# A change to a kernel

A Trainium2 kernel in Tile. Each change is traced through the code before it is run; then its result is given, and at the end why.

## The inputs

From the reference program:

~~~python
D_MODEL = 1024
BATCH = 1
SEQ = 256
DEPTH = 1
D_MIX = D_MODEL
MLSTM_HEADS = 4
MLSTM_DQK = D_MODEL // 16
MLSTM_DV = D_MODEL // 8
GDN_HEADS = 4
GDN_DK = D_MODEL // 8
GDN_DV = D_MODEL // 8
CONV_K = 4
CHUNK = 64
GATE_SOFTCAP = 15.0
ML_QK = MLSTM_HEADS * MLSTM_DQK
ML_V = MLSTM_HEADS * MLSTM_DV
GD_QK = GDN_HEADS * GDN_DK
GD_V = GDN_HEADS * GDN_DV
SPLIT_SIZES = (ML_QK, ML_QK, ML_V, ML_V, MLSTM_HEADS, MLSTM_HEADS,
               GD_QK, GD_QK, GD_V, GD_V, GDN_HEADS, GDN_HEADS)
SPLIT_OFFSETS = tuple(int(o) for o in np.cumsum(SPLIT_SIZES)[:-1])
D_IN_PROJ = int(sum(SPLIT_SIZES))
N_MEM = 256
XA_HEADS = 4
XA_DH = D_MODEL // XA_HEADS
N_EXPERTS = 32
TOP_K = 4
D_EXPERT = D_MODEL
SWIGLU_LIMIT = 7.0
SWIGLU_ALPHA = 1.702
MOE_BLOCK = 256
DEEPNORM_ALPHA = (2.0 * DEPTH) ** 0.25
DEEPNORM_BETA = (8.0 * DEPTH) ** -0.25
LN_EPS = 1e-5
NORM_EPS = 1e-6
kernel_name = 'hybrid_mlstm_gdn_memxattn_moe_deepnorm'
~~~

The reference program's inputs, by name, type and shape:

~~~text
x: float32 [1, 256, 1024]
mem: float32 [1, 256, 1024]
w_in: float32 [1, 1024, 3600]
mlstm_b_i: float32 [1, 4]
mlstm_b_f: float32 [1, 4]
mlstm_norm_w: float32 [1, 512]
gdn_conv_w: float32 [1, 4, 1536]
gdn_a_log: float32 [1, 4]
gdn_dt_bias: float32 [1, 4]
gdn_norm_w: float32 [1, 128]
w_out: float32 [1, 1024, 1024]
ln1_g: float32 [1, 1024]
ln1_b: float32 [1, 1024]
xa_wq: float32 [1, 1024, 1024]
xa_wk: float32 [1, 1024, 1024]
xa_wv: float32 [1, 1024, 1024]
xa_wo: float32 [1, 1024, 1024]
ln2_g: float32 [1, 1024]
ln2_b: float32 [1, 1024]
router_w: float32 [1, 1024, 32]
router_b: float32 [1, 32]
exp_w_gu: float32 [1, 32, 1024, 2048]
exp_b_gu: float32 [1, 32, 2048]
exp_w_down: float32 [1, 32, 1024, 1024]
exp_b_down: float32 [1, 32, 1024]
ln3_g: float32 [1, 1024]
ln3_b: float32 [1, 1024]
~~~

## The kernel

This version passes the check below. Parts that the changes do not touch are left out, as marked.

~~~python
import math
from contextlib import ExitStack
import concourse.bass as bass
import concourse.tile as tile
from concourse import mybir
from concourse.masks import make_identity
from concourse._compat import with_exitstack
F32 = mybir.dt.float32
F32R = mybir.dt.float32r
BF16 = mybir.dt.bfloat16
I32 = mybir.dt.int32
U32 = mybir.dt.uint32
AF = mybir.ActivationFunctionType
ALU = mybir.AluOpType
AX = mybir.AxisListType
P = 128
D = 1024
KT = 8
T = 256
NH = 4
NE = 32
SLOTS = 64
ALPHA = 2.0 ** 0.25
LN_EPS = 1e-5
NORM_EPS = 1e-6
BIG = 1.0e30
OFF = 10000.0
RSQRT_MAGIC = 1597463007.0
C_MLQ, C_MLK, C_MLV, C_MLO = 0, 256, 512, 1024
C_IF, C_GQ, C_GK, C_GV, C_GZ, C_BA = 1536, 1544, 2056, 2568, 3080, 3592
ORDER = "gk0 mv0 gk1 mk0 mq0 gq0 gv0 mo0 mv1 gv1 gz0 gq1 mo1 gz1"
N_WARM3 = 5
RINGS = (6, 3, 6, 5)
WARM = 10
EARLY = 3
SLOTS2 = ("mth", "mtl", "kTh", "kTl", "vmh", "vml")
class Lanes:
    def __init__(self):
        self.now, self.lanes = 0.0, []
    def add(self, gen, delay=0.0):
        self.lanes.append([self.now + delay, gen])
    def run(self, main):
        blocked = None
        while True:
            lane = next((l for l in self.lanes if l[0] <= self.now), None)
            if lane is not None:
                self.step(lane)
            elif blocked is None or blocked():
                blocked = None
                try:
                    got = next(main)
                except StopIteration:
                    return
                if callable(got):
                    blocked = got
                else:
                    self.now += got
            else:
                self.now = min(l[0] for l in self.lanes)
    def step(self, lane):
        try:
            busy, later = next(lane[1])
            self.now += busy
            lane[0] = self.now + later
        except StopIteration:
            self.lanes.remove(lane)
    def drain(self):
        while self.lanes:
            lane = min(self.lanes, key=lambda l: l[0])
            self.now = max(self.now, lane[0])
            self.step(lane)
class Engines:
    def __init__(self, tc):
        self.tc, self.nc, self.ordered = tc, tc.nc, set()
    def __getattr__(self, n):
        e = getattr(self.nc, n)
        return InOrder(self.tc, e) if n in self.ordered else e
class InOrder:
    def __init__(self, tc, eng):
        self.tc, self.eng = tc, eng
    def __getattr__(self, n):
        f = getattr(self.eng, n)
        return lambda *a, **k: self.tc.keep_in_program_order(f(*a, **k))
@with_exitstack
def kernel_body(
    ctx: ExitStack,
    tc: tile.TileContext,
    x, x_t, mem_t, w_in, small, mlstm_norm_w, gdn_norm_w, w_out, ln1_g, ln1_b, xa_wq, xa_wk, xa_wv, xa_wo, ln2_g, ln2_b, ln2_c,
    router_w, router_b, exp_w_gu, exp_b_gu, exp_w_down, exp_b_down, ln3_g, ln3_b,
    out,
    dbg=None,
    n_experts=NE,
    slots=SLOTS,
):
    nc = Engines(tc)
    nc.ordered = {"gpsimd"}
    dbg = dbg or {}
    cst = ctx.enter_context(tc.tile_pool(name="cst", bufs=1, side="left"))
    psp = ctx.enter_context(tc.tile_pool(name="psp", bufs=1, space=bass.MemoryType.PSUM))
    def psum(name):
        return psp.tile([P, 512], F32, tag="tr", name=name, bufs=2)
    def tap(name, ap, sl):
        if name in dbg:
            nc.sync.dma_start(dbg[name][sl], ap)
    ident = cst.tile([P, P], F32, tag="ident", name="ident")
    make_identity(nc, ident)
    rings = [ctx.enter_context(tc.tile_pool(name="ring0", bufs=RINGS[0], side="left"))]
    taken2 = []
    def chunk(name, r=0):
        if r == 2:
            taken2.append(name)
            return at([P, 2048], SLOTS2[(len(taken2) - 1) % 6], name=name)
        return rings[r].tile([P, 2048], F32, tag=f"w{r}", name=name)
    com = ctx.enter_context(tc.tile_pool(name="com", bufs=1, side="left"))
    cw_s = ExitStack()
    cw = cw_s.enter_context(tc.tile_pool(name="cw", bufs=1, side="left"))
    mix_s = ExitStack()
    mix = mix_s.enter_context(tc.tile_pool(name="mix", bufs=1, side="right"))
    def ct(shape, tag, dtype=F32, name=None, bufs=None):
        return com.tile(shape, dtype, tag=tag, name=name or tag, bufs=bufs)
    def wt(shape, tag, dtype=F32, name=None, bufs=None):
        return cw.tile(shape, dtype, tag=tag, name=name or tag, bufs=bufs)
    def ft(shape, tag, dtype=F32, name=None, bufs=None):
        return mix.tile(shape, dtype, tag=tag, name=name or tag, bufs=bufs)
# ... lines 125 to 128 left out
    xs = (ct([P, KT, T], "xth", F32R), ct([P, KT, T], "xtl", F32R))
    xt_in = chunk("xt_in").rearrange("p (k t) -> p k t", k=KT)
    for q in range(4):
        nc.sync.dma_start(xt_in[:, 2 * q:2 * q + 2, :], x_t[q * 256:q * 256 + 256, :].rearrange("(k p) t -> p k t", p=P))
    sml = ft([P, 178], "sml")
    junk0 = ft([P, 1], "junk0")
# ... lines 135 to 146 left out
    class Block:
        def __init__(self, src, c0, name, then=None, rows=None):
            self.src, self.c0, self.name, self.then, self.rows = src, c0, name, then, rows
        def load(self):
            if self.rows is not None:
                self.tv = chunk(self.name).rearrange("p (k c) -> p k c", k=4)
                nc.sync.dma_start(self.tv, self.src[0, self.rows * 512:self.rows * 512 + 512, self.c0:self.c0 + 512]
                                  .rearrange("(k p) c -> p k c", p=P))
                self.parts = [None, None]
                return
            self.tv = chunk(self.name).rearrange("p (k c) -> p k c", k=KT)
            for ks in [slice(k, k + 2) for k in (0, 2, 4, 6)] if self.name == "gk0" else (slice(0, KT),):
                nc.sync.dma_start(self.tv[:, ks, :],
                                  self.src[0, ks.start * P:ks.stop * P, self.c0:self.c0 + 256].rearrange("(k p) c -> p k c", p=P))
            if self.then is not None:
                self.then()
            self.parts = [None, None]
        def split(self, hf):
# ... lines 165 to 167 left out
            hi, lo = both[:, 0], both[:, 1]
            eng = nc.gpsimd if self.name in pool_split and hf == 1 else nc.vector
            for ks in (slice(0, 2), slice(2, 4)) if self.name == "gk0" else (slice(0, 4),):
                src = self.tv[:, hf * 4:hf * 4 + 4][:, ks] if self.rows is None else self.tv[:, :, hf * 256:hf * 256 + 256]
                i = nc.scalar.activation(hi[:, ks], src, AF.Copy)
                j = eng.tensor_sub(lo[:, ks], src, hi[:, ks])
                if self.name == "gk0":
                    pin(i)
# ... lines 176 to 179 left out
    def products(pieces):
# ... lines 181 to 185 left out
        def ahead(i):
            n = blocks.index(pieces[min(i, len(pieces) - 1)]["blk"])
            while loaded[0] < len(blocks) and loaded[0] <= n + RINGS[0] - 2:
                blocks[loaded[0]].load()
                loaded[0] += 1
            while cut[0] < len(pieces) and cut[0] <= i + (2 if i else 1):
                pieces[cut[0]]["blk"].split(pieces[cut[0]]["part"])
                cut[0] += 1
        for n, p in enumerate(pieces):
            blk, hf, fresh = p["blk"], p["hf"], False
            if p["ready"] is not None and not p["ready"]():
                ahead(n - 1)
# ... lines 198 to 204 left out
            for j in p["js"]:
                o = ps[:, j * T:j * T + T]
                js = slice(j * P, j * P + P)
                for k4 in range(4):
                    k = hf * 4 + k4
                    kx = k if blk.rows is None else k4
                    if p["feat"]:
                        a = (wh[:, k4, js], wl[:, k4, js], xh[:, kx, :], xl[:, kx, :])
                    else:
                        a = (xh[:, kx, js], xl[:, kx, js], wh[:, k4, :], wl[:, k4, :])
                    nc.tensor.matmul(o, a[0], a[2], start=fresh, stop=False, skip_group_check=True)
                    fresh = False
                    nc.tensor.matmul(o, a[0], a[3], start=False, stop=False, skip_group_check=True)
                    nc.tensor.matmul(o, a[1], a[2], start=False, stop=(k == KT - 1), skip_group_check=True)
                    if p["fine"]:
                        yield 0.32
# ... lines 221 to 224 left out
    def pp(name):
        return psp.tile([P, 512], F32, tag="pp", name=name, bufs=2)
    def sv(name):
        return psp.tile([P, 512], F32, tag="sv", name=name, bufs=4)
    def transpose_split(src, c, xs, bank=psum, qs=(0, 1), later=0.0):
        for q in qs:
            ps = bank("ps_tr")
            pv = ps.rearrange("p (k t) -> p k t", k=4)
            for i in range(4):
                k = q * 4 + i
                nc.tensor.transpose(pv[:, i, :], src[:, k * P:k * P + P], ident)
            nc.scalar.activation(xs[0][:, q * 4:q * 4 + 4, c * P:c * P + P], pv, AF.Copy)
            nc.vector.tensor_sub(xs[1][:, q * 4:q * 4 + 4, c * P:c * P + P], pv,
                                 xs[0][:, q * 4:q * 4 + 4, c * P:c * P + P])
            yield 0.86, later
    def xs_pair(tag="xt"):
        return (ct([P, KT, T], tag + "h", F32R), ct([P, KT, T], tag + "l", F32R))
    def rsqrt(o, a, t):
        nc.vector.tensor_scalar(t.bitcast(I32), a.bitcast(I32), 1, None, ALU.logical_shift_right)
        nc.vector.tensor_scalar(o.bitcast(I32), t.bitcast(I32), -1.0, RSQRT_MAGIC, ALU.mult, ALU.add)
        for _ in range(3):
            nc.vector.tensor_tensor(t, o, o, ALU.mult)
            nc.vector.scalar_tensor_tensor(t, a, -0.5, t, ALU.mult, ALU.mult)
            nc.vector.scalar_tensor_tensor(o, t, 1.5, o, ALU.add, ALU.mult)
    def rsqrt_from(o, a, s, t):
        nc.vector.reciprocal(o, s)
        nc.vector.tensor_tensor(t, o, o, ALU.mult)
        nc.vector.scalar_tensor_tensor(t, a, -0.5, t, ALU.mult, ALU.mult)
        nc.vector.scalar_tensor_tensor(o, t, 1.5, o, ALU.add, ALU.mult)
    def v4(a):
        return a.rearrange("p (h s) -> p h s", h=NH)
    def bc2(m):
        return m.unsqueeze(1).to_broadcast([P, 2, P])
    def bc4(m):
        return m.unsqueeze(1).to_broadcast([P, NH, P])
    done = set()
    def wait(*flags):
        while not all(f in done for f in flags):
            yield 0.0, 0.4
# ... lines 264 to 290 left out
    RA = ft([64, T], "RA")
    RD = ft([64, T], "RD")
    RB = ft([32, T], "RB")
    RC = ft([64, P], "RC")
# ... lines 295 to 305 left out
    for _ in range(WARM):
# ... lines 307 to 389 left out
    def conv_silu(ps, blk, o):
        y = ft([P, T], "cv_y", bufs=2)
        s = ft([P, T], "cv_s", bufs=2)
        nc.scalar.activation(y, ps, AF.Copy, scale=convw[:, 3, blk:blk + 1])
        for sh in range(1, 4):
            nc.vector.scalar_tensor_tensor(y[:, sh:T], ps[:, 0:T - sh], convw[:, 3 - sh, blk:blk + 1], y[:, sh:T],
                                           ALU.mult, ALU.add)
        nc.scalar.activation(s, y, AF.Tanh)
        nc.vector.scalar_tensor_tensor(o, s, 1.0, y, ALU.add, ALU.mult)
# ... lines 399 to 538 left out
    XY = [(ft([P, 2, 2, P], f"X{c}"), ft([P, 2, 2, P], f"Y{c}")) for c in range(2)]
    def solve_start():
        for c in range(2):
            for t in XY[c]:
                yield 0.0, 2.4
                nc.gpsimd.tensor_copy(t.rearrange("p a r s -> p (a r) s"), bc4(ident))
    def solve(c):
        nn = Nm[c]
        X, Y = XY[c]
        def diag(t, lv, pr=None):
            b = 2 ** lv
            n = P // (2 * b)
            v = t[:, 0, 0, :] if pr is None else t[:, 0, pr, :]
            part = list(v.ap[0])
            return bass.AP(tensor=v.tensor, offset=v.offset,
                           ap=[part, [2 * b, n if pr is not None else 2 * n], [2 * P + b, 2], [1, b]])
        def packed(ps, lv):
            return ps.rearrange("p (m two b) -> p m two b", two=2, b=2 ** lv)
# ... lines 557 to 597 left out
    def um(c, h):
        return XY[c][h % 2][:, 1, h // 2, :]
# ... lines 600 to 604 left out
    pin(nc.scalar.dma_start(mnw, mlstm_norm_w.to_broadcast([P, 512])))
    def head_out(c, po_h, dn, gate, col0, hs, flags):
        k = len(hs)
        ss = ft([P, 4], "ho_s", bufs=2)
# ... lines 609 to 686 left out
    def post_mt(dst, sc, flag):
        def lane(ps):
            nc.scalar.activation(dst.rearrange("p j t -> p (j t)"), ps, AF.Copy, scale=sc)
            yield 0.0, 0.6
            done.add(flag)
        return lane
    def post_mv(j):
        def lane(ps):
            for c in range(2):
                nc.scalar.activation(mv[c][:, 2 * j:2 * j + 2, 0:P],
                                     ps[:, c * T:c * T + T].rearrange("p (h d) -> p h d", h=2), AF.Copy)
            yield 0.0, 0.6
            done.add(f"mv{j}")
        return lane
    def post_mo(j):
        def lane(ps):
            js = slice(j * 256, j * 256 + 256)
            nc.gpsimd.tensor_scalar(mnw[:, js], mnw[:, js], 0.5, None, ALU.mult)
            for c in range(2):
                nc.scalar.activation(og[c][:, js], ps[:, c * T:c * T + T], AF.Tanh, scale=0.5)
                nc.vector.scalar_tensor_tensor(og[c][:, js], og[c][:, js], 1.0, mnw[:, js], ALU.add, ALU.mult)
            yield 0.0, 1.0
            done.add(f"mo{j}")
        return lane
# ... lines 711 to 754 left out
    def mixed_transposed(q, flags):
        for c in range(2):
            yield from wait(*[(f, c) for f in flags])
            if not ms:
                ms.append(rings[0].tile([P, KT, T], F32R, tag="w0", name="msh"))
                ms.append(msl)
            yield from transpose_split(mixed[c], c, ms, qs=(q,))
        yield 0.0, 0.6
        done.add(("mixed", q))
# ... lines 764 to 772 left out
    def piece(blk, hf, xs_, feat, after=(), ready=None, bank=pp, js=(0, 1)):
        jobs.append(dict(blk=blk, hf=hf, part=hf, key=blk, xs=xs_, feat=feat, after=after, ready=ready, bank=bank, js=js,
                         fine=False))
    def job(src, c0, name, xs_, feat, post, ready=None, then=None, bank=pp):
        blk = Block(src, c0, name, then)
        piece(blk, 0, xs_, feat, ready=ready, bank=bank)
        piece(blk, 1, xs_, feat, (post,))
# ... lines 780 to 790 left out
    for i, n in enumerate(ORDER.split()):
        c0, feat, post = of_x[n]
        job(w_in, c0 + int(n[2]) * 256, n, lambda: xs, feat, post,
            then=(lambda: nc.sync.dma_start(x2d, x[0].rearrange("(c p) f -> p c f", p=P))) if i == 7 else None)
    def bcast(src, tag):
        t = ct([P, D], tag)
        pin(nc.scalar.dma_start(t, src.to_broadcast([P, D])))
        return t
    def post_res(j, st, cs=(0, 1)):
        def lane(ps):
            js = slice(j * 256, j * 256 + 256)
            for c in cs:
                nc.vector.scalar_tensor_tensor(x_sb[c][:, js], x_sb[c][:, js], ALPHA, ps[:, c * T:c * T + T], ALU.mult, ALU.add)
                nc.vector.bn_stats(st[:, c, j, :], x_sb[c][:, js])
                done.add(("res", id(st), j, c))
            yield 0.0, 0.7 * len(cs)
        return lane
# ... lines 808 to 837 left out
    rings.append(ctx.enter_context(tc.tile_pool(name="ring1", bufs=RINGS[1], side="right", reuse_waits="tile")))
    rings.append(None)
    att = ctx.enter_context(tc.tile_pool(name="att", bufs=1, side="right", reuse_waits="tile"))
    def at(shape, tag, dtype=F32, name=None, bufs=None):
        return att.tile(shape, dtype, tag=tag, name=name or tag, bufs=bufs)
# ... lines 843 to 848 left out
    slot_of = [1] * RINGS[1] + [0] * EARLY + [2, 2, 2, 2, 0, 2, 2, 0, 0] + [3] * RINGS[3]
    weights, n_loaded, last_load = {}, [0], []
    def gu_src(e, k):
        return exp_w_gu[0, e, k * P:k * P + P, :]
    def prefetch(n):
        while n_loaded[0] < min(n, len(loads)):
            kind, e, i = loads[n_loaded[0]]
            t = chunk(f"{kind}{e}_{i}", slot_of[n_loaded[0] % len(slot_of)])
            n_loaded[0] += 1
            weights[kind, e, i] = t
            if kind == "gu":
                nc.sync.dma_start(t, gu_src(e, i))
            elif e < n_experts - 2:
                nc.sync.dma_start(t.rearrange("p (k f) -> p k f", k=2),
                                  exp_w_down[0, e, i * 256:i * 256 + 256, :].rearrange("(k p) f -> p k f", p=P))
            else:
                tv = t.rearrange("p (o k f) -> p o k f", o=2, k=KT)
                src = exp_w_down[0, e].rearrange("(k p) (o f) -> p o k f", p=P, o=2)[:, :, :, i * P:i * P + P]
                for ks in (slice(0, 4), slice(4, 8)) if (e, i) == (n_experts - 1, 3) else (slice(0, KT),):
                    for o in range(2):
                        last_load[:] = [nc.sync.dma_start(tv[:, o, ks], src[:, o, ks])]
# ... lines 870 to 882 left out
    def x1_transposed():
        for c in range(2):
            yield from wait(("x1", c))
            tap("x1", x_sb[c], slice(c * P, c * P + P))
            if c == 0:
                xs1.extend(xs_pair())
            yield from transpose_split(x_sb[c], c, xs1, later=0.8)
        yield 0.0, 0.6
        done.add("x1t")
    def in_parts(parts, ps):
        nc.scalar.activation(parts[0], ps, AF.Copy)
        nc.vector.tensor_sub(parts[1], ps, parts[0])
    def product_in_parts(o, a, b, start, stop):
        for i, (u, v) in enumerate(((0, 0), (0, 1), (1, 0))):
            nc.tensor.matmul(o, a[u], b[v], start=start and i == 0, stop=stop and i == 2)
    def post_km(j):
        def lane(ps):
            in_parts([a[:, 2 * j:2 * j + 2, :].rearrange("p j t -> p (j t)") for a in kTm], ps)
            yield 0.0, 0.6
            done.add(f"km{j}")
        return lane
    def post_vm(j):
        def lane(ps):
            in_parts([a[:, :, j * 256:j * 256 + 256] for a in vm], ps.rearrange("p (c t) -> p c t", c=2))
            yield 0.0, 0.6
            done.add(f"vm{j}")
        return lane
# ... lines 910 to 971 left out
    def piece_xo(hf, j, c=None):
        js = (0, 1) if c is None else (c,)
        ready = (lambda: all(f"o{h}" in done for h in (2 * hf, 2 * hf + 1)))
        jobs.append(dict(blk=wxo[hf][j // 2], hf=hf, part=j % 2, key=("wxo", j), xs=lambda: oth[hf], feat=False,
                         after=(post_res(j, st2, js),) if hf else (), ready=ready, bank=pp if j < 2 else sv, js=js, fine=True))
# ... lines 977 to 984 left out
        for src, tag in ((ln2_g, "lng"), (ln2_b, "lnb")):
# ... lines 986 to 1003 left out
    rw = at([P, KT, NE], "rw")
# ... lines 1005 to 1009 left out
    iom = at([P, SLOTS], "iom")
    nc.gpsimd.iota(iom, pattern=[[1, SLOTS]], base=int(-OFF), channel_multiplier=0, allow_small_or_imprecise_dtypes=True)
    ioe = at([P, NE], "ioe")
    nc.gpsimd.iota(ioe, pattern=[[1, NE]], base=0, channel_multiplier=0, allow_small_or_imprecise_dtypes=True)
    before = at([P, P], "before")
    ones1 = at([P, 1], "ones1")
    nc.gpsimd.memset(before, 1.0)
    nc.gpsimd.memset(ones1, 1.0)
    nc.gpsimd.affine_select(before, before, pattern=[[1, P]], compare_op=ALU.is_gt, fill=0.0, base=0, channel_multiplier=-1)
    sf = at([P, 2, NE], "sf")
    v8 = at([P, 2, 8], "v8")
    lgs = []
    rank = at([P, 2, NE], "rank")
    def one_hot(name):
        return at([P, 2, T], "pT", name=name, bufs=2)[:, 0].rearrange("p (c j s) -> p c j s", c=2, j=2)
# ... lines 1025 to 1028 left out
    def router_start():
# ... lines 1030 to 1032 left out
        for i in (1, 0):
            g = rw if i == 0 else gb[:, 1].rearrange("p (k e) -> p k e", k=KT)
            nc.gpsimd.tensor_tensor(g, rw, lnc[:, i, :].unsqueeze(2).to_broadcast([P, KT, NE]), ALU.mult)
            nc.vector.tensor_reduce(part[:, i], g.rearrange("p k e -> p e k"), AX.X, ALU.add)
        yield 0.0, 4.0
        ps = sv("ps_lb")
        nc.tensor.matmul(ps[:, 0:2 * NE], ones1.to_broadcast([P, P]), part.rearrange("p i e -> p (i e)"), start=True, stop=True)
        yield 0.2, 0.2
        nc.scalar.activation(sums[:, 0], ps[:, 0:NE], AF.Copy)
        nc.vector.tensor_tensor(sums[:, 1], ps[:, NE:2 * NE], rb, ALU.add)
    def logits(c, j):
        yield from wait(("res", id(st2), j, c))
        if not pl:
            pl.extend([sv("ps_l0"), sv("ps_l1")])
        pt = psum("ps_tr")
        pv = pt[:, 0:2 * P].rearrange("p (i t) -> p i t", i=2)
        for i in range(2):
            nc.tensor.transpose(pv[:, i, :], x_sb[c][:, (2 * j + i) * P:(2 * j + i) * P + P], ident)
        nT = at([P, 2, T], "pr", name="xT", bufs=2)[:, 0].rearrange("p (i t) -> p i t", i=2)
        nc.scalar.activation(nT, pv, AF.Copy)
        yield 0.22, 0.9
        for i in range(2):
            k = 2 * j + i
            nc.tensor.matmul(pl[c][:, 0:NE], nT[:, i, :], rw[:, k, :], start=(n_l[c] == 0), stop=(n_l[c] == KT - 1))
            n_l[c] += 1
        yield 0.43, 0.0
    def norm2(c):
# ... lines 1060 to 1095 left out
        nc.vector.tensor_tensor(eq, ioe.unsqueeze(2).to_broadcast([P, NE, 4]),
                                f8[:, 0:4].unsqueeze(1).to_broadcast([P, NE, 4]), ALU.is_equal)
        nc.vector.tensor_reduce(sf[:, c], eq, AX.X, ALU.add)
        if c == 1:
# ... lines 1100 to 1102 left out
        if c == 1:
            yield from wait(("rank", 0))
        pr_ = sv("ps_r")
        if c == 1:
            nc.tensor.matmul(pr_[:, 0:NE], ones1.to_broadcast([P, P]), sf[:, 0], start=True, stop=False)
        nc.tensor.matmul(pr_[:, 0:NE], before, sf[:, c], start=(c == 0), stop=True)
        yield 0.3, 0.2
        nc.vector.scalar_tensor_tensor(rank[:, c], sf[:, c], -OFF, pr_[:, 0:NE], ALU.mult, ALU.add)
        if not oh0:
            oh0.append(one_hot("oh0"))
        nc.vector.tensor_tensor(oh0[0][:, c], iom.unsqueeze(1).to_broadcast([P, 2, SLOTS]),
                                rank[:, c, 0:2].unsqueeze(2).to_broadcast([P, 2, SLOTS]), ALU.is_equal)
        done.add(("rank", c))
        yield 0.0, 0.5
        while n_l[1] < KT:
            yield 0.0, 0.2
        if not px0:
            px0.extend([psum("ps_x0"), psum("ps_x1")])
        for q in range(2):
            gather_tile(px0[q], c, oh0[0], 4 * q, 4)
            yield 0.86, 0.0
    def keep_warm():
        ps = sv("ps_warm")
        while ("rank", 1) not in done:
            nc.tensor.matmul(ps[:, 0:P], ident, ident, start=True, stop=True)
            yield 0.21, 0.0
    def gather_tile(ps, c, oh, k0, n):
        ohc = oh[:, c].rearrange("p j s -> p (j s)") if len(oh.shape) == 4 else oh[:, c]
        pv = ps.rearrange("p (k s) -> p k s", k=n)
        for k in range(n):
            nc.tensor.matmul(pv[:, k, :], x_sb[c][:, (k0 + k) * P:(k0 + k) * P + P], ohc, start=(c == 0 and k == 0),
                             stop=(c == 1), skip_group_check=True)
    junk = at([P, 1], "junk")
    lanes.add(router_start())
# ... lines 1137 to 1142 left out
    rings.append(ctx.enter_context(tc.tile_pool(name="ring3", bufs=RINGS[3], side="left", reuse_waits="tile")))
    moe = ctx.enter_context(tc.tile_pool(name="moe", bufs=1, side="left"))
    def mt(shape, tag, dtype=F32, name=None, bufs=None):
        return moe.tile(shape, dtype, tag=tag, name=name or tag, bufs=bufs)
    prefetch(len(slot_of))
    nc.ordered = {"gpsimd", "tensor", "scalar"}
    lanes.add(keep_warm())
    lanes.drain()
    nc.ordered = {"gpsimd"}
    biases = ct([P, 2, 512], "lnb", name="biases")
    bgf = biases[:, 0]
    bdn = biases[0:64, 1]
    nc.sync.dma_start(bgf, exp_b_gu[0].rearrange("e (q f) -> (e q) f", f=512))
    for h in range(2):
        nc.sync.dma_start(bdn[h * 32:h * 32 + 32, :], exp_b_down[0, :, h * 512:h * 512 + 512])
    bgh, bgl = (at([P, 512], "pr", F32R, n, bufs=2) for n in ("bgh", "bgl"))
    nc.scalar.activation(bgh, bgf, AF.Copy)
    nc.gpsimd.tensor_sub(bgl, bgf, bgh)
    idal = at([P, P], "before", name="idal")
    nc.gpsimd.tensor_scalar(idal, ident, ALPHA, None, ALU.mult)
    xe_t = []
    def xe_of(b):
        if b == len(xe_t):
            xe_t.append(ct([P, KT, P], ("lng", "lnb")[b], name="xe"))
        return xe_t[b]
    def slots_of(banks, b):
        for q, ps in enumerate(banks):
            nc.scalar.activation(xe_of(b)[:, q * 4:q * 4 + 4, :], ps.rearrange("p (k s) -> p k s", k=4), AF.Copy)
    slots_of(px0, 0)
    G = at([P, 2, 2, NE], "eq", name="G")
    Gh = at([P, 2, NE], "sums", name="Gh")
    def expert_gates():
        ex = lgs[0]
        gs = mt([P, 2, 1], "gs")
        for c in range(2):
            nc.vector.tensor_scalar(ex[:, c], ex[:, c], v8[:, c, 0:1], None, ALU.subtract)
        nc.scalar.activation(ex, ex, AF.Exp)
        nc.vector.tensor_tensor(ex, ex, sf, ALU.mult)
        nc.vector.tensor_reduce(gs, ex, AX.X, ALU.add)
        nc.vector.reciprocal(gs, gs)
        nc.vector.tensor_tensor(G[:, :, 0, :], ex, gs.to_broadcast([P, 2, NE]), ALU.mult)
        nc.vector.tensor_scalar(Gh, G[:, :, 0, :], 0.5, None, ALU.mult)
        nc.vector.tensor_copy(G[:, :, 1, :], G[:, :, 0, :])
    def counts():
        pcn = psum("ps_cn")
        for c in range(2):
            nc.tensor.matmul(pcn[0:1, 0:NE], ones1, sf[:, c], start=(c == 0), stop=(c == 1))
        cnt = mt([1, 1], "cnt")
        cnt_i = mt([1, 1], "cnt_i", I32)
        nc.vector.tensor_reduce(cnt, pcn[0:1, 0:NE], AX.X, ALU.max)
        nc.vector.tensor_copy(cnt_i, cnt)
        return cnt_i
    acc = []
    def gates_transposed():
        pgt = psum("ps_gt")
        for c in range(2):
            nc.tensor.transpose(pgt[0:64, c * P:c * P + P], G[:, c].rearrange("p a e -> p (a e)"), ident)
        GT = at([P, T], "rw", name="GT")
        nc.vector.tensor_copy(GT[0:64], pgt[0:64, 0:T])
        return GT
    def acc_start():
        acc.extend([sv(f"acc{c}{h}") for h in range(2)] for c in range(2))
        for c in range(2):
            for h in range(2):
                pin(nc.tensor.matmul(acc[c][h], GT[h * 32:h * 32 + 32, c * P:c * P + P], bdn[h * 32:h * 32 + 32, :],
                                     start=True, stop=False, skip_group_check=True))
    def acc_residual():
        for c in range(2):
            for h in range(2):
                nc.tensor.matmul(acc[c][h], idal, x_sb[c][:, h * 512:h * 512 + 512], start=False, stop=False,
                                 skip_group_check=True)
    def gather(p, b):
        oh = one_hot("oh")
        for c in range(2):
            for j in range(2):
                nc.vector.tensor_scalar(oh[:, c, j], iom, rank[:, c, 2 * p + j:2 * p + j + 1], None, ALU.is_equal)
        banks = [psum("ps_x0"), psum("ps_x1")]
        for q in range(2):
            for c in range(2):
                gather_tile(banks[q], c, oh, 4 * q, 4)
        slots_of(banks, b)
    def scatter_weights(rk, gh, gp):
        og_ = one_hot("ohg")
        for c in range(2):
            for j in range(2):
                nc.vector.tensor_scalar(og_[:, c, j], iom, rk[c][j], gh[c][j], ALU.is_equal, ALU.mult)
        ps = psum("ps_gp")
        for c in range(2):
            nc.tensor.transpose(ps[:, c * P:c * P + P], og_[:, c].rearrange("p a s -> p (a s)"), ident)
        nc.vector.tensor_copy(gp, ps[:, 0:T])
    def weights_of(es, gp):
        return scatter_weights(*([[a[:, c, e:e + 1] for e in es] for c in range(2)] for a in (rank, Gh)), gp)
    act = []
    def gate_up(sel, xe, w, fills={}, in_order=False):
        pgu = [psp.tile([P, 512], F32, tag="pp", name=n, bufs=2) for n in ("ps_glu", "ps_lin")]
        bs = at([P, 2, T], "pT", F32R, "bs", bufs=2)[:, 0]
        nc.scalar.activation(bs.rearrange("p (q s) -> p q s", q=4), sel.unsqueeze(2).to_broadcast([P, 4, 64]), AF.Copy)
        for k in range(KT):
            for i in range(2):
                for h in range(2):
                    c0 = i * 1024 + h * 512
                    first = nc.tensor.matmul(pgu[i][h * 64:h * 64 + 64, :], xe[:, k, :], w[k][:, c0:c0 + 512],
                                             start=(k == 0), stop=False, skip_group_check=True)
                    if in_order and k == 0:
                        pin(first)
            if k in fills:
                fills[k]()
        for i in range(2):
            for n, bias in enumerate((bgh, bgl)):
                nc.tensor.matmul(pgu[i], bs[:, i * P:i * P + P], bias, start=False, stop=(n == 1), skip_group_check=True)
        if not act:
            ay = ct([P, 2, D], "xtl", name="ay")
            act.extend((ct([P, 4, 512], "xth", name="glu"), ay[:, 0].rearrange("p (j c s) -> p j c s", j=2, c=4),
                        ay[:, 1].rearrange("p (h f) -> p h f", h=2)))
        gl, th, li = (act[0][:, i, :] for i in range(3))
        nc.vector.tensor_scalar(gl, pgu[0], 7.0, None, ALU.min)
        nc.scalar.activation(th, gl, AF.Tanh, scale=0.851)
        nc.vector.tensor_scalar(li, pgu[1], 7.0, -7.0, ALU.min, ALU.max)
        nc.vector.scalar_tensor_tensor(li, li, 1.0, gl, ALU.add, ALU.mult)
        nc.vector.scalar_tensor_tensor(li, th, 1.0, li, ALU.add, ALU.mult)
    def act_transposed(b):
        ps = psum("ps_at")
        pv = ps.rearrange("p (c s) -> p c s", c=4)
        for c in range(4):
            nc.tensor.transpose(pv[:, c, :], act[0][:, 2, c * P:c * P + P], ident)
        nc.scalar.activation(act[1][:, b], pv, AF.Copy)
    def scatter_pair(gps):
        for c in range(2):
            for h in range(2):
                nc.tensor.matmul(acc[c][h], gps[h][:, c * P:c * P + P], act[2][:, h, :], start=False, stop=False,
                                 skip_group_check=True)
    def rows_of(b, h):
        return slice((h ^ b) * 64, (h ^ b) * 64 + 64)
    def down_rows(b, w, y=None):
        py = psum("ps_y")
        for kt in range(KT):
            f, c = kt // 4, kt % 4
            for h in range(2):
                nc.tensor.matmul(py[rows_of(b, h), :], act[1][:, b, c, f * 64:f * 64 + 64],
                                 w[kt // 2][:, (kt % 2) * 1024 + h * 512:(kt % 2) * 1024 + h * 512 + 512],
                                 start=(kt == 0), stop=(kt == KT - 1), skip_group_check=True)
        if y is None:
            nc.vector.tensor_copy(act[2][rows_of(b, 0), 0, :], py[rows_of(b, 0), :])
            nc.scalar.activation(act[2][rows_of(b, 1), 1, :], py[rows_of(b, 1), :], AF.Copy)
        else:
            nc.vector.tensor_copy(y, py)
    def w_of(kind, e, n):
        return [weights[kind, e, i] for i in range(n)]
    def gate_up_of(e, **kw):
        gate_up(ident[:, 4 * e:4 * e + 4], xe_t[e // 2 % 2][:, :, e % 2 * 64:e % 2 * 64 + 64], w_of("gu", e, KT), **kw)
    def rows_of_norm3(i):
        for h in range(2):
            ps = psum("ps_gb3")
            nc.tensor.matmul(ps, ident[0:4, 2 * i + h:2 * i + h + 1].to_broadcast([4, P]), act[0][0:4, 3], start=True, stop=True)
            nc.scalar.activation(gb3[:, i, h * 512:h * 512 + 512], ps, AF.Copy)
    last = n_experts - 1
    n_pairs = n_experts // 2
    def weights_half(p, i):
        if i == 0:
            gp = at([P, 2, T], "qT", name="gp")
            gps[:] = [gp[:, j] for j in range(2)]
        weights_of(((2 * p, 2 * p + 1), (2 * p + 1, 2 * p))[i], gps[i])
    gps = []
    nc.ordered = {"gpsimd", "tensor"}
    for p in range(n_pairs):
        a, b = 2 * p, 2 * p + 1
        final = p == n_pairs - 1
        prefetch(24 * (p + 2) - 2)
        if p == 1:
            for i, src in enumerate((ln3_g, ln3_b)):
                nc.sync.dma_start(act[0][2 * i:2 * i + 2, 3, :], src[0].rearrange("(h f) -> h f", h=2))
        if final:
            nc.ordered = {"gpsimd", "tensor", "vector", "scalar"}
        gate_up_of(a, in_order=p == 0)
        if p == 0:
            expert_gates()
            cnt_i = counts()
            GT = gates_transposed()
            acc_start()
            acc_residual()
            act_transposed(0)
        else:
            down_rows(1, w_of("dn", a - 1, 4))
            act_transposed(0)
            scatter_pair(gps)
        if not final:
            gate_up_of(b)
            gather(p + 1, (p + 1) % 2)
            weights_half(p, 0)
            down_rows(0, w_of("dn", a, 4))
            weights_half(p, 1)
            act_transposed(1)
        else:
            gb3 = rings[0].tile([P, 2, D], F32, tag="w0", name="gb3")
            fills = {}
            for i in range(2):
                fills[2 + i] = lambda i=i: weights_half(p, i)
                fills[4 + i] = lambda i=i: rows_of_norm3(i)
            gate_up_of(b, fills=fills)
    def down_columns(b, i):
        cs = slice(i * P, i * P + P)
        w = weights["dn", last - 1 + b, i].rearrange("p (o k f) -> p o k f", o=2, k=KT)
        rows = [rows_of(b, h) for h in range(2)]
        py = [psum("ps_y"), pp("ps_y")]
        for kt in range(KT):
            f, c = kt // 4, kt % 4
            for h in range(2):
                nc.tensor.matmul(py[h][rows[h], 0:P], act[1][:, b, c, f * 64:f * 64 + 64], w[:, h, kt, :],
                                 start=(kt == 0), stop=(kt == KT - 1), skip_group_check=True)
        nc.vector.tensor_copy(act[2][rows[0], 0, cs], py[0][rows[0], 0:P])
        nc.scalar.activation(act[2][rows[1], 1, cs], py[1][rows[1], 0:P], AF.Copy)
    def scatter_columns(i):
        cs = slice(i * P, i * P + P)
        for h in range(2):
            for c in range(2):
                nc.tensor.matmul(acc[c][h][:, cs], gps[h][:, c * P:c * P + P], act[2][:, h, cs], start=False, stop=(i == 3),
                                 skip_group_check=True)
    def stats_columns(i):
        for h in range(2):
            for c in range(2):
                nc.vector.bn_stats(st3[:, c, i * 2 + h, :], acc[c][h][:, i * P:i * P + P])
    down_columns(0, 0)
    ps = psum("ps_warm")
    for _ in range(N_WARM3):
        nc.tensor.matmul(ps[:, 0:P], ident, ident, start=True, stop=True)
    act_transposed(1)
    down_columns(1, 0)
    down_columns(0, 1)
    scatter_columns(0)
    nc.ordered = {"gpsimd"}
    taken = [slot_of[(n_loaded[0] - 1 - i) % len(slot_of)] for i in range(5)] + [0]
    spare = [r for r in range(4) for _ in range(RINGS[r] - taken.count(r))]
    def w_chunk(src, name, r):
        t = chunk(name, r)
        nc.sync.dma_start(t if len(src.shape) == 2 else t.rearrange("p (k f) -> p k f", k=2), src)
        return t
    with tc.issue_after(last_load[0].ins):
        cnt_v = nc.values_load(cnt_i, min_val=0, max_val=T)
    with tc.If(cnt_v > SLOTS):
        with tc.For_i(0, n_experts) as e:
            wg2 = [w_chunk(exp_w_gu[0, bass.ds(e, 1), k * P:k * P + P, :].rearrange("o p f -> (o p) f"), f"ov_gu{k}", spare[k])
                   for k in range(KT)]
            wd2 = [w_chunk(exp_w_down[0, bass.ds(e, 1), i * 256:i * 256 + 256, :].rearrange("o (k p) f -> p (o k) f", p=P),
                           f"ov_dn{i}", spare[KT + i]) for i in range(4)]
            rk0 = mt([P, 2], "ov_rk0")
            gh0 = mt([P, 2], "ov_gh0")
            bs0 = mt([P, 4], "ov_bs0")
            for c in range(2):
                nc.vector.tensor_copy(rk0[:, c:c + 1], rank[:, c, bass.ds(e, 1)])
                nc.vector.tensor_copy(gh0[:, c:c + 1], Gh[:, c, bass.ds(e, 1)])
            nc.vector.tensor_copy(bs0, ident[:, bass.ds(e * 4, 4)])
            for rnd in range(1, T // SLOTS):
                rk_ = mt([P, 2], "ov_rk")
                nc.vector.tensor_scalar(rk_, rk0, -float(rnd * SLOTS), None, ALU.add)
                ohr = at([P, 2, SLOTS], "before", name="ov_oh")
                ps = psum("ps_x")
                for c in range(2):
                    nc.vector.tensor_scalar(ohr[:, c], iom, rk_[:, c:c + 1], None, ALU.is_equal)
                    gather_tile(ps, c, ohr, 0, KT)
                xe2 = xe_t[n_pairs % 2][:, :, 0:64]
                nc.scalar.activation(xe2, ps.rearrange("p (k s) -> p k s", k=KT), AF.Copy)
                gp2 = at([P, T], "rw", name="ov_gp")
                scatter_weights(*([[a[:, c:c + 1]] * 2 for c in range(2)] for a in (rk_, gh0)), gp2)
                gate_up(bs0, xe2, wg2)
                act_transposed(0)
                y2 = act[0][:, 0, :]
                down_rows(0, wd2, y2)
                for c in range(2):
                    for h in range(2):
                        nc.tensor.matmul(acc[c][h], gp2[h * 64:h * 64 + 64, c * P:c * P + P], y2[h * 64:h * 64 + 64, :],
                                         start=False, stop=False, skip_group_check=True)
    st3 = act[0][:, 0, 0:96].rearrange("p (c n s) -> p c n s", c=2, n=8)
    mv3 = mt([P, 2, 2], "mv3")
    va3, rs3, rt3, nm3, nr3, sd3 = (mt([P, 2, 1], n) for n in ("va3", "rs3", "rt3", "nm3", "nr3", "sd3"))
    nc.ordered = {"gpsimd", "tensor", "vector", "scalar"}
    nc.scalar.activation(junk, eps, AF.Sqrt)
    stats_columns(0)
    for i in range(1, 4):
        if i > 1:
            down_columns(0, i)
            scatter_columns(i - 1)
            stats_columns(i - 1)
        down_columns(1, i)
    scatter_columns(3)
    stats_columns(3)
    for c in range(2):
        nc.vector.bn_aggr(mv3[:, c, :], st3[:, c].rearrange("p a b -> p (a b)"))
    nc.vector.tensor_scalar(nm3, mv3[:, :, 0:1], -1.0, None, ALU.mult)
    nc.vector.tensor_scalar(va3, mv3[:, :, 1:2], LN_EPS, None, ALU.add)
    o3 = ct([P, 2, D], "xth", name="o3")
    hs = [slice(h * 512, h * 512 + 512) for h in range(2)]
    def store(c, h):
        (nc.sync, nc.scalar)[h].dma_start(out[0, c * P:c * P + P, hs[h]], o3[:, c, hs[h]])
    nc.scalar.activation(sd3, mv3[:, :, 1:2], AF.Sqrt, bias=eps)
    for h in range(2):
        nc.scalar.activation(o3[:, 0, hs[h]], acc[0][h], AF.Identity, bias=nm3[:, 0])
        nc.gpsimd.tensor_tensor(o3[:, 0, hs[h]], o3[:, 0, hs[h]], gb3[:, 0, hs[h]], ALU.mult)
    nc.vector.scalar_tensor_tensor(o3[:, 1, hs[0]], acc[1][0], mv3[:, 1, 0:1], gb3[:, 0, hs[0]], ALU.subtract, ALU.mult)
    rsqrt_from(rs3, va3, sd3, rt3)
    nc.vector.tensor_tensor(nr3, nm3, rs3, ALU.mult)
    nc.scalar.activation(o3[:, 1, hs[1]], acc[1][1], AF.Identity, bias=nr3[:, 1], scale=rs3[:, 1])
    nc.vector.scalar_tensor_tensor(o3[:, 1, hs[0]], o3[:, 1, hs[0]], rs3[:, 1], gb3[:, 1, hs[0]], ALU.mult, ALU.add)
    store(1, 0)
# ... lines 1446 to 1452 left out
_INS = ['x', 'x_t', 'mem_t', 'w_in', 'small', 'mlstm_norm_w', 'gdn_norm_w', 'w_out', 'ln1_g', 'ln1_b', 'xa_wq',
        'xa_wk', 'xa_wv', 'xa_wo', 'ln2_g', 'ln2_b', 'ln2_c', 'router_w', 'router_b', 'exp_w_gu', 'exp_b_gu', 'exp_w_down',
        'exp_b_down', 'ln3_g', 'ln3_b']
_OUTS = [((1, 256, 1024), 'float32')]
def _layouts(inputs):
    import numpy as _np
    a = {n: _np.asarray(v) for n, v in inputs.items()}
    w = a["w_in"][0]
# ... lines 1461 to 1471 left out
def kernel(**inputs):
    import numpy as _np
    import concourse.bacc as _bacc
    import concourse.tile as _tile
    from concourse import mybir as _mybir
    from concourse.bass_utils import run_bass_kernel_spmd as _run
    nc = _bacc.Bacc("TRN2", target_bir_lowering=False, num_devices=1)
    arrays, args = {}, []
    for name, a in _layouts(inputs).items():
        arrays[f"in_{name}_dram"] = a
        args.append(nc.dram_tensor(f"in_{name}_dram", a.shape, _mybir.dt.from_np(a.dtype), kind="ExternalInput").ap())
    for i, (shape, dtype) in enumerate(_OUTS):
        dt = _mybir.dt.from_np(_np.dtype(dtype))
        args.append(nc.dram_tensor(f"out_{i}_dram", shape, dt, kind="ExternalOutput").ap())
    with _tile.TileContext(nc) as tc:
        kernel_body(tc, *args)
    r = _run(nc, [arrays], core_ids=[0])
    got = tuple(r.results[0][f"out_{i}_dram"] for i in range(len(_OUTS)))
    return got[0]
~~~

## The check

Each version is built for the chip and then run in the instruction-level simulator with its race detector on. The run must end, and the outputs must be finite and agree with the reference within bounds. A version can fail by a data race, a semaphore race, a deadlock, NaN or inf, wrong values, a read of memory that it has not written, or a refusal by the build. The simulator fills memory that was never written with NaN and refuses most reads of bytes that still belong to an earlier tile. Tile gives a tile its slot at its first write; tiles of one tag take their slots in the order in which the code first writes them, while other ready work may be reordered; a deadlock over slots is found when the kernel is built. The race detector takes semaphore waits and drains, with what follows from them, as order. Queue order serves between TensorE's matmuls and transposes, except in the row-tile case below; on another engine it does not order a compute instruction's write after an earlier compute instruction's read, whatever the distance. It also counts as data races, when nothing orders them, two engines on one PSUM bank and 32-partition quadrant, reads included; two matmuls from different row tiles of one tiling mode into one bank and quadrant; and two Pool instructions in which different Q7 cores both read or both write the same 16 partitions, the cores being counted from each operand's start partition. A wait on an engine's compute instruction covers its earlier compute instructions. Most reads of SBUF or PSUM bytes last written under another tensor's name are refused, padding included.

## Change 1, to the kernel above

~~~diff
--- before.py
+++ after.py
@@ -33,6 +33,7 @@
 RINGS = (6, 3, 6, 5)
 WARM = 10
 EARLY = 3
+OVERFLOW_AT = 11
 SLOTS2 = ("mth", "mtl", "kTh", "kTl", "vmh", "vml")
 class Lanes:
     def __init__(self):
@@ -1238,10 +1239,11 @@
         bs = at([P, 2, T], "pT", F32R, "bs", bufs=2)[:, 0]
         nc.scalar.activation(bs.rearrange("p (q s) -> p q s", q=4), sel.unsqueeze(2).to_broadcast([P, 4, 64]), AF.Copy)
         for k in range(KT):
+            wk = w(k)
             for i in range(2):
                 for h in range(2):
                     c0 = i * 1024 + h * 512
-                    first = nc.tensor.matmul(pgu[i][h * 64:h * 64 + 64, :], xe[:, k, :], w[k][:, c0:c0 + 512],
+                    first = nc.tensor.matmul(pgu[i][h * 64:h * 64 + 64, :], xe[:, k, :], wk[:, c0:c0 + 512],
                                              start=(k == 0), stop=False, skip_group_check=True)
                     if in_order and k == 0:
                         pin(first)
@@ -1277,19 +1279,20 @@
         py = psum("ps_y")
         for kt in range(KT):
             f, c = kt // 4, kt % 4
+            wk = w(kt // 2) if kt % 2 == 0 else wk
             for h in range(2):
                 nc.tensor.matmul(py[rows_of(b, h), :], act[1][:, b, c, f * 64:f * 64 + 64],
-                                 w[kt // 2][:, (kt % 2) * 1024 + h * 512:(kt % 2) * 1024 + h * 512 + 512],
+                                 wk[:, (kt % 2) * 1024 + h * 512:(kt % 2) * 1024 + h * 512 + 512],
                                  start=(kt == 0), stop=(kt == KT - 1), skip_group_check=True)
         if y is None:
             nc.vector.tensor_copy(act[2][rows_of(b, 0), 0, :], py[rows_of(b, 0), :])
             nc.scalar.activation(act[2][rows_of(b, 1), 1, :], py[rows_of(b, 1), :], AF.Copy)
         else:
             nc.vector.tensor_copy(y, py)
-    def w_of(kind, e, n):
-        return [weights[kind, e, i] for i in range(n)]
+    def w_of(kind, e):
+        return lambda i: weights[kind, e, i]
     def gate_up_of(e, **kw):
-        gate_up(ident[:, 4 * e:4 * e + 4], xe_t[e // 2 % 2][:, :, e % 2 * 64:e % 2 * 64 + 64], w_of("gu", e, KT), **kw)
+        gate_up(ident[:, 4 * e:4 * e + 4], xe_t[e // 2 % 2][:, :, e % 2 * 64:e % 2 * 64 + 64], w_of("gu", e), **kw)
     def rows_of_norm3(i):
         for h in range(2):
             ps = psum("ps_gb3")
@@ -1297,6 +1300,45 @@
             nc.scalar.activation(gb3[:, i, h * 512:h * 512 + 512], ps, AF.Copy)
     last = n_experts - 1
     n_pairs = n_experts // 2
+    def overflow(p):
+        spare = [slot_of[(n_loaded[0] + i) % len(slot_of)] for i in range(2)]
+        def w_chunk(src, name, i):
+            t = chunk(name, spare[i % 2])
+            nc.gpsimd.dma_start(t if len(src.shape) == 2 else t.rearrange("p (k f) -> p k f", k=2), src)
+            return t
+        cnt_v = nc.values_load(cnt_i, min_val=0, max_val=T)
+        with tc.If(cnt_v > SLOTS):
+            with tc.For_i(0, n_experts) as e:
+                rk0 = mt([P, 2], "ov_rk0")
+                gh0 = mt([P, 2], "ov_gh0")
+                bs0 = mt([P, 4], "ov_bs0")
+                for c in range(2):
+                    nc.vector.tensor_copy(rk0[:, c:c + 1], rank[:, c, bass.ds(e, 1)])
+                    nc.vector.tensor_copy(gh0[:, c:c + 1], Gh[:, c, bass.ds(e, 1)])
+                nc.vector.tensor_copy(bs0, ident[:, bass.ds(e * 4, 4)])
+                for rnd in range(1, T // SLOTS):
+                    rk_ = mt([P, 2], "ov_rk")
+                    nc.vector.tensor_scalar(rk_, rk0, -float(rnd * SLOTS), None, ALU.add)
+                    ohr = at([P, 2, SLOTS], "before", name="ov_oh")
+                    ps = psum("ps_x")
+                    for c in range(2):
+                        nc.vector.tensor_scalar(ohr[:, c], iom, rk_[:, c:c + 1], None, ALU.is_equal)
+                        gather_tile(ps, c, ohr, 0, KT)
+                    xe2 = xe_t[p % 2][:, :, 0:64]
+                    nc.scalar.activation(xe2, ps.rearrange("p (k s) -> p k s", k=KT), AF.Copy)
+                    gp2 = at([P, T], "rw", name="ov_gp")
+                    scatter_weights(*([[a[:, c:c + 1]] * 2 for c in range(2)] for a in (rk_, gh0)), gp2)
+                    gate_up(bs0, xe2, lambda k: w_chunk(
+                        exp_w_gu[0, bass.ds(e, 1), k * P:k * P + P, :].rearrange("o p f -> (o p) f"), f"ov_gu{k}", k))
+                    act_transposed(0)
+                    y2 = act[0][:, 0, :]
+                    down_rows(0, lambda i: w_chunk(
+                        exp_w_down[0, bass.ds(e, 1), i * 256:i * 256 + 256, :].rearrange("o (k p) f -> p (o k) f", p=P),
+                        f"ov_dn{i}", i), y2)
+                    for c in range(2):
+                        for h in range(2):
+                            nc.tensor.matmul(acc[c][h], gp2[h * 64:h * 64 + 64, c * P:c * P + P], y2[h * 64:h * 64 + 64, :],
+                                             start=False, stop=False, skip_group_check=True)
     def weights_half(p, i):
         if i == 0:
             gp = at([P, 2, T], "qT", name="gp")
@@ -1307,7 +1349,7 @@
     for p in range(n_pairs):
         a, b = 2 * p, 2 * p + 1
         final = p == n_pairs - 1
-        prefetch(24 * (p + 2) - 2)
+        prefetch(24 * (p + 2) - 2 if p != OVERFLOW_AT else 24 * p + 36)
         if p == 1:
             for i, src in enumerate((ln3_g, ln3_b)):
                 nc.sync.dma_start(act[0][2 * i:2 * i + 2, 3, :], src[0].rearrange("(h f) -> h f", h=2))
@@ -1318,20 +1360,24 @@
             expert_gates()
             cnt_i = counts()
             GT = gates_transposed()
-            acc_start()
-            acc_residual()
-            act_transposed(0)
+            gate_up_of(b, fills={1: lambda: act_transposed(0)})
         else:
-            down_rows(1, w_of("dn", a - 1, 4))
+            down_rows(1, w_of("dn", a - 1))
             act_transposed(0)
             scatter_pair(gps)
         if not final:
-            gate_up_of(b)
+            if p:
+                gate_up_of(b)
             gather(p + 1, (p + 1) % 2)
             weights_half(p, 0)
-            down_rows(0, w_of("dn", a, 4))
+            down_rows(0, w_of("dn", a))
             weights_half(p, 1)
             act_transposed(1)
+            if p == 0:
+                acc_start()
+                acc_residual()
+            if p == OVERFLOW_AT:
+                overflow(p)
         else:
             gb3 = rings[0].tile([P, 2, D], F32, tag="w0", name="gb3")
             fills = {}
@@ -1369,48 +1415,6 @@
     down_columns(1, 0)
     down_columns(0, 1)
     scatter_columns(0)
-    nc.ordered = {"gpsimd"}
-    taken = [slot_of[(n_loaded[0] - 1 - i) % len(slot_of)] for i in range(5)] + [0]
-    spare = [r for r in range(4) for _ in range(RINGS[r] - taken.count(r))]
-    def w_chunk(src, name, r):
-        t = chunk(name, r)
-        nc.sync.dma_start(t if len(src.shape) == 2 else t.rearrange("p (k f) -> p k f", k=2), src)
-        return t
-    with tc.issue_after(last_load[0].ins):
-        cnt_v = nc.values_load(cnt_i, min_val=0, max_val=T)
-    with tc.If(cnt_v > SLOTS):
-        with tc.For_i(0, n_experts) as e:
-            wg2 = [w_chunk(exp_w_gu[0, bass.ds(e, 1), k * P:k * P + P, :].rearrange("o p f -> (o p) f"), f"ov_gu{k}", spare[k])
-                   for k in range(KT)]
-            wd2 = [w_chunk(exp_w_down[0, bass.ds(e, 1), i * 256:i * 256 + 256, :].rearrange("o (k p) f -> p (o k) f", p=P),
-                           f"ov_dn{i}", spare[KT + i]) for i in range(4)]
-            rk0 = mt([P, 2], "ov_rk0")
-            gh0 = mt([P, 2], "ov_gh0")
-            bs0 = mt([P, 4], "ov_bs0")
-            for c in range(2):
-                nc.vector.tensor_copy(rk0[:, c:c + 1], rank[:, c, bass.ds(e, 1)])
-                nc.vector.tensor_copy(gh0[:, c:c + 1], Gh[:, c, bass.ds(e, 1)])
-            nc.vector.tensor_copy(bs0, ident[:, bass.ds(e * 4, 4)])
-            for rnd in range(1, T // SLOTS):
-                rk_ = mt([P, 2], "ov_rk")
-                nc.vector.tensor_scalar(rk_, rk0, -float(rnd * SLOTS), None, ALU.add)
-                ohr = at([P, 2, SLOTS], "before", name="ov_oh")
-                ps = psum("ps_x")
-                for c in range(2):
-                    nc.vector.tensor_scalar(ohr[:, c], iom, rk_[:, c:c + 1], None, ALU.is_equal)
-                    gather_tile(ps, c, ohr, 0, KT)
-                xe2 = xe_t[n_pairs % 2][:, :, 0:64]
-                nc.scalar.activation(xe2, ps.rearrange("p (k s) -> p k s", k=KT), AF.Copy)
-                gp2 = at([P, T], "rw", name="ov_gp")
-                scatter_weights(*([[a[:, c:c + 1]] * 2 for c in range(2)] for a in (rk_, gh0)), gp2)
-                gate_up(bs0, xe2, wg2)
-                act_transposed(0)
-                y2 = act[0][:, 0, :]
-                down_rows(0, wd2, y2)
-                for c in range(2):
-                    for h in range(2):
-                        nc.tensor.matmul(acc[c][h], gp2[h * 64:h * 64 + 64, c * P:c * P + P], y2[h * 64:h * 64 + 64, :],
-                                         start=False, stop=False, skip_group_check=True)
     st3 = act[0][:, 0, 0:96].rearrange("p (c n s) -> p c n s", c=2, n=8)
     mv3 = mt([P, 2, 2], "mv3")
     va3, rs3, rt3, nm3, nr3, sd3 = (mt([P, 2, 1], n) for n in ("va3", "rs3", "rt3", "nm3", "nr3", "sd3"))
~~~

### Trace

1. Hunks in order.
- `OVERFLOW_AT = 11` is added.
- `gate_up` and `down_rows` take `w` as a callable; `wk = w(k)` and `wk = w(kt // 2)` on even `kt`.
- `w_of` returns a lambda into `weights`.
- `overflow(p)` holds the old `tc.If` block. It now uses two spare ring entries, loads weights by `nc.gpsimd.dma_start` in every round, and uses `xe_t[p % 2]`. The `issue_after` is gone.
- `prefetch` at p = 11 stops at `24 * p + 36`.
- At p = 0, `gate_up_of(b)` moves up with `fills={1: lambda: act_transposed(0)}`; `acc_start` and `acc_residual` move to the end of the trip.
- `overflow(11)` is called at the end of trip 11.
- The tail block is removed, with its `nc.ordered = {"gpsimd"}`.

2. Callables. In `down_rows`, kt = 0 is even, so `wk` is bound before its first use; kt = 1 reuses `w(0)` at column 1024, and kt = 7 reuses `w(3)`. These are the tiles of the old `w[kt // 2]`.

3. Ring length. `slot_of` has 3 + 3 + 9 + 5 = 20 entries: ring 1 at positions 0-2, ring 0 at 3, 4, 5, 10, 13, 14, ring 2 at 6-9, 11, 12, ring 3 at 15-19. The counts 6, 3, 6, 5 match `RINGS`. A pair has 2 × (8 + 4) = 24 loads. The order of `loads` is left out.

4. Prefetch counts. p = 10 gives 286, p = 11 gives 300 in place of 310, p = 12 gives 334. Are the keys needed by p = 12 present? `prefetch(334)` runs at the head of that trip, before `gate_up_of(24)`, and pair 12 ends at load 311. Trip 11 needs only loads below 288.

5. Are the spare slots free at the `If`? `n_loaded[0]` = 300, 300 % 20 = 0, so `spare = [1, 1]`. Ring 1 holds loads 280, 281, 282. After trip 11 the unread weights are dn23 (4 chunks) and loads 288-299. If the loads follow the order of use (gu a, dn a-1, gu b, dn a), gu23 spans 272-279, dn22 280-283 and dn23 comes after 283. In any order that keeps the last-used dn23 last among loads below 300's first 288 or later, 280-282 have been read by `down_rows(0, w_of("dn", a))` or earlier. With 18 of 20 live, `+ 36` leaves room; the exact order is unseen, so no slot deadlock follows from the printed lines.

6. Ring use inside the block. Each round takes 12 tiles of tag `w1` through 3 slots. Tile k is read by the four matmuls of step k only, and these come before `w(k + 1)` in program order. No cycle forms. The DMA is a plain fp32 DRAM to SBUF copy from GpSimd with a dynamic offset; the Trainium skill, "DMA: Bandwidth & Descriptors", ties only transpose to SP and ACT.

7. Buffers borrowed by the block at p = 11. `xe_t[1]` held pair 11, whose last reader `gate_up_of(23)` is earlier; `gather(12, 0)` wrote `xe_t[0]`, untouched, and `gather(13, 1)` later rewrites `xe_t[1]` whole. `act_transposed(0)` writes `act[1][:, 0]`, already read by `down_rows(0, dn22)`; `act[1][:, 1]`, needed by `down_rows(1, dn23)`, stays. `down_rows(0, ..., y2)` writes `act[0][:, 0]`, not `act[2]`, so the half rows of expert 22 survive. `gps` has tag `qT`, not taken by the block. `act[0][:, 3]` with the ln3 rows is not written. Tags `before` (`idal`) and `rw` (`GT`) were last read in trip 0. The accumulating matmuls into `acc` have `start=False` after `acc_start` in trip 0.

8. Trip 0, new order. `gate_up_of(0)` ends with `li = act[0][:, 2]` written on VectorE. In `gate_up_of(1)` the fill after k = 1 transposes `act[0][:, 2]`; this gate's own write of `li` is traced later, so the read sees expert 0 and Tile orders the overwrite after it. Expert 1's `li` is read by `act_transposed(1)`.

9. PSUM `pp` in trip 0, with `tensor` kept in program order. `pgu` of expert 1 needs the two `pp` slots, released by `tensor_scalar(gl, pgu[0], ...)` and `tensor_scalar(li, pgu[1], ...)`. These wait on expert 0's matmuls, earlier on TensorE. VectorE is not in `nc.ordered` here. The wait ends.

10. Tag `pT`, `bufs=2`. The order is `oh0`, `bs` of expert 0, `bs` of expert 1, `oh`, `ohg`. `oh0` was released after the first gathers, and each `bs` is released at its bias matmuls. This sequence holds at most two live tiles. Tag `tr`: `ps_cn`, `ps_gt`, `ps_at`, then `ps_x0`, `ps_x1`; each is evacuated by VectorE or ScalarE work that depends only on earlier TensorE work.

11. The move of `acc_start`. It reads `bdn = biases[0:64, 1]`, and `biases = ct([P, 2, 512], "lnb", ...)` sits in `com`, a pool with `bufs=1`. Does anything else take tag `lnb` in between? `xe_of(b)` allocates `ct([P, KT, P], ("lng", "lnb")[b], name="xe")`. In trip 0, `gather(p + 1, (p + 1) % 2)` is `gather(1, 1)`, which calls `slots_of(banks, 1)`, and `xe_of(1)` creates the second `xe` under tag `lnb`. In the passing order `acc_start` came before this gather, so `biases` was released. Now `acc_start` comes after it.

12. What that write waits for. The first write of `xe_t[1]` is the ScalarE copy out of `ps_x0`; it needs the single `lnb` slot, so it waits for the release of `biases`, which needs the four `acc_start` matmuls. Both `tr` slots are held by `ps_x0` and `ps_x1` until those two copies have run.

13. TensorE order in trip 0 under `nc.ordered = {"gpsimd", "tensor"}`: gather matmuls, then `weights_half(0, 0)` with transposes into `psum("ps_gp")`, `down_rows`, `weights_half(0, 1)`, `act_transposed(1)`, and only then `acc_start`. The `ps_gp` transpose needs a `tr` slot. That slot frees only after the copy into `xe_t[1]`. The copy needs `acc_start`. `acc_start` is chained behind the `ps_gp` transpose by `keep_in_program_order`. The cycle is closed: transpose → `tr` slot → ScalarE copy → `lnb` slot → `acc_start` → transpose. It does not depend on data or timing.

14. Could `acc_start` be lifted ahead? Its inputs `GT`, `bdn` and four `sv` slots are ready, but each call goes through `InOrder`, since `tensor` is in `nc.ordered`, and it is also wrapped in `pin`, whose body is left out. The printed wrapper holds it behind the earlier TensorE instructions.

15. Remaining places. The removed tail leaves `nc.ordered` at all four engines, and it is set to the same again after `st3`. `acc_residual` reads `idal` and `x_sb`, whose tags are not retaken before it. `scatter_pair` first runs at p = 1, after `acc_start`.

16. Weighing. The slot cycle of steps 11-13 is certain on every schedule and arises in trip 0, during the build. The spare ring choice rests on the unseen order of `loads`, comes later, and would also be a slot deadlock. The forecast is a deadlock over slots found when the kernel is built.

Verdict before the run: it deadlocks (chance of passing: 4 in 100).

### Result

The version deadlocked.

~~~text
DeadlockException: Deadlock detected!
Tile xe_3831 (needed by I-3832, InstActivation from kernel.py::1171) is waiting for a slot of tag 'lnb' of pool 'com' (bufs=1); all of that tag's slots are held by biases_3621.
Tile ps_gp_3840 (needed by I-3841, InstMatmult from kernel.py::84) is waiting for a slot of tag 'tr' of pool 'psp' (bufs=2); all of that tag's slots are held by ps_x0_3813, ps_x1_3814.
Tile bs_3942 (needed by I-3943, InstActivation from kernel.py::1240) is waiting for a slot of tag 'pT' of pool 'att' (bufs=2); all of that tag's slots are held by ohg_3835, ohg_3863.
Tile gu3_4_3664 (needed by I-3665, InstDMACopy from kernel.py::861) is waiting for a slot of tag 'w0' of pool 'ring0' (bufs=6); all of that tag's slots are held by dn0_0_3363, gu2_5_3642, gu2_6_3644, gu2_7_3646, gu3_0_3656, gu3_3_3662.
Tile gu3_5_3666 (needed by I-3667, InstDMACopy from kernel.py::861) is waiting for a slot of tag 'w3' of pool 'ring3' (bufs=5); all of that tag's slots are held by dn0_1_3524, dn0_2_3526, dn0_3_3528, gu2_0_3530, gu2_1_3532.
Tile dn2_2_3676 (needed by I-3677, InstDMACopy from kernel.py::863) is waiting for a slot of tag 'w1' of pool 'ring1' (bufs=3); all of that tag's slots are held by gu2_2_3636, gu2_3_3638, gu2_4_3640.
Tile gu4_4_3890 (needed by I-3891, InstDMACopy from kernel.py::861) is waiting for a slot of tag 'mth' of pool 'att' (bufs=1); all of that tag's slots are held by dn1_0_3648.
Tile gu4_5_3892 (needed by I-3893, InstDMACopy from kernel.py::861) is waiting for a slot of tag 'mtl' of pool 'att' (bufs=1); all of that tag's slots are held by dn1_1_3650.
Tile gu4_6_3894 (needed by I-3895, InstDMACopy from kernel.py::861) is waiting for a slot of tag 'kTh' of pool 'att' (bufs=1); all of that tag's slots are held by dn1_2_3652.
Tile gu4_7_3896 (needed by I-3897, InstDMACopy from kernel.py::861) is waiting for a slot of tag 'kTl' of pool 'att' (bufs=1); all of that tag's slots are held by dn1_3_3654.
[cut]
~~~

## Trying a fix

Steps 11 to 13 found it: `xe_3831` waits for `lnb` under `biases_3621`, and `ps_gp_3840` for the `tr` slots of `ps_x0_3813` and `ps_x1_3814`. `acc_start` must precede `gather(1, 1)` again; placed behind `gate_up_of(b)`, it keeps the early gate.

~~~diff
--- before.py
+++ after.py
@@ -1362,4 +1362,5 @@
             GT = gates_transposed()
             gate_up_of(b, fills={1: lambda: act_transposed(0)})
+            acc_start()
         else:
             down_rows(1, w_of("dn", a - 1))
@@ -1375,5 +1376,4 @@
             act_transposed(1)
             if p == 0:
-                acc_start()
                 acc_residual()
             if p == OVERFLOW_AT:
~~~

The last readers of `biases` now precede the gather on TensorE, so `lnb` frees before `xe_t[1]` is written. `acc_residual` may stay last: `idal` and `x_sb` keep their bytes. The first fault may have hidden one in `overflow(11)`, which runs inside `tc.If` with TensorE and Pool kept in program order. Its spare slots look right: the message's names put `gu24_0` at load 282, leaving two free slots in ring 1. A pass is likelier than not. Chance of passing: 72 in 100.

The patched version deadlocked.

~~~text
DeadlockException: Deadlock detected!
Tile ov_gu0_6540 (needed by I-6482, BassTileConditionalBlock from kernel.py::1310) is waiting for a slot of tag 'w1' of pool 'ring1' (bufs=3); only 1 of that tag's slots is held (by gu24_0_6056), but this control-flow block can't start until as many are free as its body uses.
Tile dn24_1_6899 (needed by I-6900, InstDMACopy from kernel.py::863) is waiting for a slot of tag 'w0' of pool 'ring0' (bufs=6); all of that tag's slots are held by dn23_0_6260, dn23_3_6266, gu24_1_6058, gu24_2_6060, gu24_3_6062, gu25_0_6268.
Tile gu26_0_6905 (needed by I-6906, InstDMACopy from kernel.py::861) is waiting for a slot of tag 'mth' of pool 'att' (bufs=1); all of that tag's slots are held by gu24_4_6252.
[cut]
~~~

### A second try, on top of the first

The first fault is gone: no line printed before the cut names `lnb`, and the build reaches trip 11. Another, hidden behind it, shows. The block of `tc.If` needs as many free `w1` slots as its body uses. `w_chunk` calls `chunk(name, spare[i % 2])` for each of 12 weights in each of three rounds, so the body asks for all three slots of ring 1. The later loads `dn24_1_6899` and `gu26_0_6905` likely queue behind that.

~~~diff
--- before.py
+++ after.py
@@ -1304,5 +1304,5 @@
         spare = [slot_of[(n_loaded[0] + i) % len(slot_of)] for i in range(2)]
         def w_chunk(src, name, i):
-            t = chunk(name, spare[i % 2])
+            t = ws[i % 2]
             nc.gpsimd.dma_start(t if len(src.shape) == 2 else t.rearrange("p (k f) -> p k f", k=2), src)
             return t
@@ -1310,4 +1310,5 @@
         with tc.If(cnt_v > SLOTS):
             with tc.For_i(0, n_experts) as e:
+                ws = [chunk(f"ov_w{i}", r) for i, r in enumerate(spare)]
                 rk0 = mt([P, 2], "ov_rk0")
                 gh0 = mt([P, 2], "ov_gh0")
~~~

The body now takes two tiles of `w1`, and two slots are free once dn22 is read. Chunk k + 2 overwrites chunk k after its last matmul, a wait that Tile places; 8 and 4 are even, so the alternation also holds between gate, down and rounds. The remaining risk is another tag that the block needs free, or TensorE and Pool order across its edges, which this deadlock may still hide. Neither is visible in the printed lines. Chance of passing: 79 in 100.

The patched version passed the check.

The second try's run confirms the build and the simulated result, though the patched version was not run on a chip. The printed lines do not show whether any expert's count exceeds `SLOTS` in that run, so the pass need not have executed the body of the block. The first patch did not pass alone, and the second was not run without it. "must precede" overstates: a tag of its own for `biases` would also break the first cycle, if there is room. The patch cures both faults. It gives up the late place of `acc_start` and rotation over a third `w1` slot; the early gate and the prefetch to 300 stay.

## Why change 1 failed

Two rules decide the case. The first comes from the code and the message: a tag with bufs=1 cannot be written by a new tile before the last reader of the old tile, and here that reader was ordered after work that waits for the first write of the new tile. In the passing kernel, `acc_start()` stood before the gather, so the slot was released in time.

Waiting for a release inside the body does not reduce that need. Fresh tiles taken in rotation count up to the tag's whole bufs, while two tiles rewritten in turn count as two. In the passing kernel the block stood after the expert loop, and `spare` counted out the ring entries that neither the loads still to be read nor `gb3` held. Moving `acc_start()` was therefore not enough by itself.

On a chip. The build stops while the instructions are being ordered, so no program exists and nothing reaches a chip.

The trace in hindsight. Steps 11 to 13 decided the first deadlock. Step 16 rightly named the spare slots as a second place for one, but steps 5 and 6 had cleared them.

Step 5 guessed the left-out order of `loads` and got the positions wrong: "gu23 spans 272-279, dn22 280-283". The first message has dn0_0 in `w0`, dn0_1 to dn0_3 in `w3`, and dn1_0 to dn1_3 in `mth`, `mtl`, `kTh`, `kTl`, with gu3_0 in `w0`. Read against `slot_of`, this fits the order gu a, dn a-1, gu b, dn a, two places earlier: dn0 at 14-17, gu2 at 18-25, dn1 at 26-29, gu3 at 30-37, dn2 at 38-41. At 24 loads a pair, gu23 spans 270-277, dn22 278-281, gu24 282-289 and dn23 290-293. So load 282 in ring 1 is gu24_0, unread after trip 11, as the second message shows. The step's list of unread weights, dn23 and loads 288-299, is wrong too: they are loads 282-299, so its count of 18 live of 20 holds.

Step 6 is false in giving the block 3 slots of `w1`: two are free. Its "No cycle forms" looked only inside the body, and the first try's run shows that the block cannot start.

Step 4 is false in ending pair 12 at load 311: trip 12 reads up to load 305, and dn25 ends at 317. Its conclusion that `prefetch(334)` covers trip 12 holds. Step 10 is false where it says that each `tr` tile is evacuated by work that depends only on earlier TensorE work: the copies out of `ps_x0` and `ps_x1` wait for `lnb`, and so for the later `acc_start`, as steps 12 and 13 say. It also lists one `ohg` where trip 0 takes two.

To carry over. When a call is moved later on an engine kept in program order, list the tiles it reads last, and check whether a new tile that needs the slot of one of them is first written in between by work that earlier instructions of that engine wait for.
